# A change to a kernel

A Trainium2 kernel in raw Bass. Each change is traced through the code before it is run; then its result is given, and at the end why.

## The inputs

From the reference program:

~~~python
D_MODEL = 1024
BATCH = 1
SEQ = 256
DEPTH = 2
N_MEM = 256
D_FF = 2816
EPS = 1e-6
GLA_HEADS = 4
GLA_DK = D_MODEL // 2 // GLA_HEADS
GLA_DV = D_MODEL // GLA_HEADS
GLA_GATE_RANK = 16
GLA_GATE_TAU = 16.0
GLA_CHUNK = 64
MLA_HEADS = 8
MLA_Q_RANK = 384
MLA_KV_RANK = 256
MLA_NOPE = 128
MLA_ROPE = 64
MLA_DV = 128
ROPE_BASE = 10000.0
Q_BLOCK = 128
MEM_HEADS = 4
MEM_DH = 128
MEM_Q_WIDTH = MEM_HEADS * MEM_DH
MIX_WIDTH = D_MODEL + MEM_Q_WIDTH
GLA_WIDTHS = (GLA_HEADS * GLA_DK, GLA_HEADS * GLA_DK, GLA_HEADS * GLA_DV,
              GLA_GATE_RANK, GLA_HEADS * GLA_DV, MEM_Q_WIDTH)
GLA_IN = sum(GLA_WIDTHS)
GLA_SPLITS = tuple(int(c) for c in np.cumsum(GLA_WIDTHS)[:-1])
MLA_WIDTHS = (MLA_Q_RANK, MLA_KV_RANK, MLA_ROPE, MEM_Q_WIDTH)
MLA_IN = sum(MLA_WIDTHS)
MLA_SPLITS = tuple(int(c) for c in np.cumsum(MLA_WIDTHS)[:-1])
N_GLA = (DEPTH + 1) // 2
N_MLA = DEPTH // 2
DEPTH_2 = 1
D_MIX = D_MODEL
D_LRU = D_MIX // 2
LRU_HEADS = 8
CONV_WIDTH = 4
LRU_C = 8.0
def setup_inputs(seed=0):
    out = dict(first_inputs(seed))
    for name, value in second_inputs(seed + 1).items():
        if name != "x":
            out[name + "_2"] = value
    return out
def setup_inputs(seed=0):
    import zlib
    import numpy as np
    out = dict(_drawn_inputs(seed))
    spreads = {}
    factors = {'ffn1_norm': 3.083,
     'ffn2_norm': 3.936,
     'mem_norm': 7.709,
     'memq_norm': 8.0,
     'memk_norm': 8.0,
     'gla_out_norm': 4.093,
     'mla_q_norm': 8.0,
     'mla_kv_norm': 8.0,
     'mla_qn_norm': 8.0,
     'mla_qr_norm': 8.0,
     'mla_kn_norm': 8.0,
     'mla_kr_norm': 8.0,
     'norm1_g_2': 4.01,
     'conv_b_2': 3.542,
     'lru_ba_f_2': 29.041,
     'lru_bx_f_2': 27.014,
     'lru_ba_b_2': 33.028,
     'lru_bx_b_2': 21.443,
     'norm2_g_2': 4.974,
     'normf_g_2': 22.856}
    for name, (base, spread) in spreads.items():
        noise = np.random.default_rng([zlib.crc32(name.encode()), seed]).standard_normal(out[name].shape)
        drawn = base * np.exp(spread * noise) if base else spread * noise
        out[name] = __import__('jax').numpy.asarray(drawn.astype(out[name].dtype))
    for name, factor in factors.items():
        out[name] = (out[name] * factor).astype(out[name].dtype)
    return out
~~~

## The kernel

This version passes the check below. Parts that the changes do not touch are left out, as marked.

~~~python
from contextlib import ExitStack
import concourse.bass as bass
from concourse import mybir
import numpy as np
ALU = mybir.AluOpType
ACT = mybir.ActivationFunctionType
AX = mybir.AxisListType
F32 = mybir.dt.float32
F32R = mybir.dt.float32r
BF16 = mybir.dt.bfloat16
I32 = mybir.dt.int32
P = 128
D = 1024
KD = D // P
T = 256
# ... lines 16 to 18 left out
HALF = 512
# ... lines 20 to 23 left out
GH, GDK, GDV, GRANK, GC = 4, 128, 256, 16, 64
# ... lines 25 to 34 left out
NE, CAP, FE = 16, 32, 2048
# ... lines 36 to 39 left out
SLOT = 2048
# ... lines 41 to 50 left out
NVA = _pack([("ffn1", 16), ("ffn2", 16), ("mix", 16), ("mem", 16), ("norm1", 8), ("norm2", 8), ("gla_b", 4),
             ("memq", 2), ("memk", 2), ("mlaq", 3), ("mlakv", 2), ("qn", 1), ("kn", 1), ("kr", 1), ("qr", 1),
             ("conv_w", 16), ("conv_b", 4)])
NVB = _pack([("ba_f", 4), ("ba_b", 4), ("bx_f", 4), ("bx_b", 4), ("lam_f", 4), ("lam_b", 4)])
C_ID, C_ONES, C_BLK, C_ROT, C_CAUSAL, C_GMASK, C_IOTA, C_PIDX, C_EPS, C_MEAN, C_SEL, C_PART = 0, 128, 256, 384, 512, 640, 768, 800, 801, 802, 930, 947
NCONST = 979
# ... lines 57 to 94 left out
def program(nc, A, out):
    ctx = ExitStack()
    with ctx:
        def sem(name):
            return ctx.enter_context(nc.semaphore(name))
        def place(name, n):
            at = -(-nc.sbuf_base // 32) * 32
            return ctx.enter_context(nc.sbuf_tensor(name, [P, n], F32)), at
        ARENA = 18304
        bulk, bulk_at = place("bulk", 10 * SLOT + ARENA)
        keep, keep_at = place("keep", 52736 - 10 * SLOT - ARENA)
# ... lines 106 to 120 left out
        memhat = words(KD * T).rearrange("p (k t) -> p k t", k=KD)
        memT = words(KD * T).rearrange("p (k t) -> p k t", k=KD)
        cst = words(NCONST)
        ident, ones = cst[:, C_ID:C_ID + P], cst[:, C_ONES:C_ONES + P]
        blk, rotm = cst[:, C_BLK:C_BLK + P], cst[:, C_ROT:C_ROT + P]
        causal, gmask = cst[:, C_CAUSAL:C_CAUSAL + P], cst[:, C_GMASK:C_GMASK + P].bitcast(I32)
        mean = cst[:, C_MEAN:C_MEAN + P]
        iota, pidx, epsc = cst[:, C_IOTA:C_IOTA + CAP], cst[:, C_PIDX:C_PIDX + 1], cst[:, C_EPS:C_EPS + 1]
        vec = words(NVA + NVB)
        lam8 = words(8)
        small = words(256)
# ... lines 132 to 136 left out
        rcol = small[:, 28:30]
        rounded = {}
        def hi(ap):
            n = 1
            for d in ap.shape[1:]:
                n *= d
            at = (bulk_at if ap.tensor.name == bulk.name else keep_at) + 4 * ap.offset
            key = (at, n)
            if key not in rounded:
                rounded[key] = nc.alloc_sbuf_tensor_at(f"part{at}", [P, n], F32R, offset=at)
            return bass.AP(rounded[key], 0, [[n, P]] + [list(d) for d in ap.ap[1:]])
        def as32(ap):
            return hi(ap).bitcast(F32)
        zero_bf = ctx.enter_context(nc.sbuf_tensor("zero_bf", [1, HALF], BF16))
        def vcol(name, i=0):
            base = VROW[name] + (NVA if name in ("ba_f", "bx_f", "lam_f", "ba_b", "bx_b", "lam_b") else 0)
            return vec[:, base + i:base + i + 1]
        ps = ctx.enter_context(nc.psum_tensor("ps", [P, 8, HALF], F32))
        def bank(b):
            return ps[:, b, :]
        ybank = ps[:, 4:8, :].rearrange("p (t h) n -> p t h n", t=TT)
        def yT(k):
            return ps[:, 4 + k // 2, (k % 2) * T:(k % 2 + 1) * T]
        def slot(s):
            return wall[:, s * SLOT:(s + 1) * SLOT]
# ... lines 162 to 165 left out
        def wide(b):
            w = (1, 2, None, 8, 7, 4, 6, 3, 0, 5)[b]
            if w is None:
                return keep[:, 2 * KD * T:4 * KD * T]
            return bulk[:, 2 * w * SLOT:2 * (w + 1) * SLOT]
        ident_loaded = sem("ident_loaded")
        const_loaded = sem("const_loaded")
# ... lines 173 to 178 stand in the diff
        alpha_loaded = sem("alpha_loaded")
        gout_loaded = sem("gout_loaded")
        rope_loaded = sem("rope_loaded")
        four_loaded = sem("four_loaded")
        router_loaded = sem("router_loaded")
# ... lines 184 to 189 left out
        gu_hi = sem("gu_hi")
        dn_hi = sem("dn_hi")
        gu_split = sem("gu_split")
# ... lines 193 to 218 left out
        rsum_done = sem("rsum_done")
# ... lines 220 to 228 left out
        xnT_act = sem("xnT_act")
# ... lines 230 to 233 left out
        zero_ready = sem("zero_ready")
# ... lines 235 to 304 left out
        def out_of(name):
            _, _, eng, n = where[name]
            return (act_out if eng == "act" else dve_out), n
        def tbank(name):
            return bank(where[name][1])
# ... lines 310 to 531 left out
        def w_hi(f, b, i):
            return view((9232, 0)[1 - b if f == 3 else b] + i * SLOT, SLOT)
# ... lines 534 to 547 left out
        alow_w = view(17664, KD * GRANK).rearrange("p (k c) -> p k c", k=KD)
# ... lines 549 to 574 left out
        xe = flat(memhat)[:, 3 * HALF:3 * HALF + KD * CAP].rearrange("p (k s) -> p k s", k=KD)
        eout = flat(xT)[:, 0:2 * HALF].rearrange("p (h n) -> p h n", h=2)
        E0 = 8 * SLOT
# ... lines 578 to 586 left out
        rw = cst[:, C_BLK:C_BLK + 2 * P].rearrange("p (k e) -> p k e", k=KD)
        sel, mean_part = cst[:, C_SEL:C_SEL + NE + 1], cst[:, C_PART:C_PART + CAP]
        normf = flat(memT)[:, D:2 * D]
        gain2 = small[:, 240:240 + KD]
        mhalf = small[:, 248:248 + TT]
        mem_rows = slot(8).rearrange("p (t d) -> p t d", t=TT)
# ... lines 593 to 609 left out
        def _(sp):
            def w8(w, c0, n):
                return w.rearrange("(k p) n -> p k n", p=P)[:, :, c0:c0 + n]
            def gu_loads(f, c, b):
                L, second = f // 2, f % 2
                wg, wu = [A[f"ffn{second + 1}_w_{n}"][L] for n in ("gate", "up")]
                after(sp, gu_used, f, c)
                if f % 2 and isinstance(c, int) and c == 1:
                    sp.wait_ge(wout_used, (3, CAT // 2 + 3)[f // 2])
                for i, w in enumerate((wg, wu)):
                    src = w.rearrange("(k p) n -> p k n", p=P)[:, :, bass.ds(c * CW, CW)]
                    landing = gate0_loaded if isinstance(c, int) and f == c == i == 0 else gu_ready[b]
                    sp.dma_start(slot(3 * b + i).rearrange("p (k n) -> p k n", k=KD), src).then_inc(landing, 16)
            def dn_load(f, c, b):
                wd = A[f"ffn{f % 2 + 1}_w_down"][f // 2]
                after(sp, dn_used, f, c)
                if f % 2 and isinstance(c, int) and c == 1:
                    sp.wait_ge(wout_used, (CAT // 2, CAT)[f // 2])
                src = wd.rearrange("(j p) n -> p j n", p=P)[:, bass.ds(c * 2, 2), :]
                sp.dma_start(slot(3 * b + 2).rearrange("p (j n) -> p j n", j=2), src).then_inc(dn_ready[b], 16)
            def ffn_chunk(f, c, b):
                gu_loads(f, c, b)
                dn_load(f, c, b)
            def ffn_loads(f):
# ... lines 634 to 639 stand in the diff
                    dn_load(0, 1, 1 - p)
                else:
                    ffn_chunk(f, 0, p)
                    ffn_chunk(f, 1, 1 - p)
                with sp.Fori(1, N_ODD) as i:
                    ffn_chunk(f, 2 * i, p)
                    ffn_chunk(f, 2 * i + 1, 1 - p)
                ffn_chunk(f, NCH - 1, p)
            def mix_loads(n0, n1):
                for n in range(n0, n1):
# ... lines 650 to 653 left out
                    if n >= MIX_SLOTS:
                        mix_slot_free(sp, n - MIX_SLOTS)
                    s = mslot(key)
                    if what.startswith("memkv"):
                        dst, src = s.rearrange("p (k n) -> p k n", k=KD), w8(A["mem_w_kv"][int(what[-1])], i * CW, CW)
                    elif what == "gla":
                        dst, src = s.rearrange("p (k n) -> p k n", k=KD), w8(A["gla_w_in"][0], i, CW)
                    elif what == "mla":
                        dst, src = s.rearrange("p (k n) -> p k n", k=KD)[:, :, 0:i[1]], w8(A["mla_w_in"][0], i[0], i[1])
                        if i[1] < CW:
                            sp.dma_start(s.rearrange("p (k n) -> p k n", k=KD)[:, :, i[1]:CW],
                                         w8(A["mla_w_in"][0], i[0] + P, ROPE)).then_inc(mix_ready[n % MIX_SLOTS], 16)
                    elif what == "uq":
# ... lines 667 to 670 left out
                        for dst, c, width in parts[:-1]:
                            src = w8(A["mla_w_uq"][0], i * 384 + c, width)
                            sp.dma_start(dst, src).then_inc(mix_ready[n % MIX_SLOTS], 16)
                        dst, c, width = parts[-1]
                        src = w8(A["mla_w_uq"][0], i * 384 + c, width)
                    elif what == "ukv":
                        dst = s.rearrange("p (k n) -> p k n", k=2)
                        src = w8(A["mla_w_ukv"][0], i * D, D)
                    elif what == "win2":
                        dst, src = s.rearrange("p (k n) -> p k n", k=KD), w8(A["w_in_2"], i * CW, CW)
                    elif what == "wout2":
                        dst = s.rearrange("p (j n) -> p j n", j=2)
                        src = A["w_out_2"].rearrange("(c j p) n -> c p j n", p=P, j=2)[i]
                    else:
                        dst = s.rearrange("p (j n) -> p j n", j=2)
                        src = A["w_out"][int(what[-1])].rearrange("(c j p) n -> c p j n", p=P, j=2)[i]
                    sp.dma_start(dst, src).then_inc(mix_ready[n % MIX_SLOTS], 16)
            def expert_load(e, i, n):
                w = A[("w_gate_2", "w_up_2", "w_down_2")[i // 4]]
                w = w[bass.ds(e, 1)].rearrange("a k n -> (a k) n") if not isinstance(e, int) else w[e]
                if i < 8:
                    src = w.rearrange("(p k) n -> p (k n)", p=P)[:, (i % 4) * 2 * SLOT:(i % 4 + 1) * 2 * SLOT]
                else:
                    src = w.rearrange("(j p b) n -> j p (b n)", j=NJ, p=P)[i - 8]
                sp.dma_start(wide(wide_of(n)), src).then_inc(moe_ready[wide_of(n)], 16)
            sp.dma_start(ident, A["const"][:, C_ID:C_ID + P]).then_inc(ident_loaded, 16)
            for t in range(TT):
                sp.dma_start(xn[:, t, :], A["x"][0][t * P:(t + 1) * P, :]).then_inc(x_loaded[t], 16)
# ... lines 699 to 702 left out
            sp.dma_start(rope_t, A["rope"]).then_inc(rope_loaded, 16)
# ... lines 704 to 706 left out
            sp.wait_ge(gu_used, NFFN * NCH)
            for i, key in enumerate(LATE):
                sp.dma_start(mslot(key).rearrange("p (k n) -> p k n", k=KD), w8(A["w_in_2"], key[1] * CW, CW)).then_inc(late_loaded[i], 16)
            mix_loads(NMLA + 5, len(mix_slots))
            sp.wait_ge(dn_used, NFFN * NCH)
            for i in range(12):
                if i == 0:
                    sp.wait_ge(tile_done, done("fo3"))
                if i == 2:
                    sp.wait_ge(lru_in, 1)
                if i == 3:
                    sp.wait_ge(tile_done, done("fb3"))
                if i == 4:
                    sp.wait_ge(lru_out, 2)
                if i in (5, 7):
                    sp.wait_ge(wout_used, CAT + (2, 4)[(i - 5) // 2])
                if i >= WIDES:
                    sp.wait_ge(moe_used, i - WIDES + 1)
                expert_load(0, i, i)
            with sp.Fori(0, 4) as q:
                for m in range(36):
                    sp.wait_ge(moe_used, 36 * q + 12 + m - RING + 1)
                    expert_load(3 * q + 1 + m // 12, m % 12, 12 + m)
                sp.sem_inc(moe_last, 16)
            for m in range(35):
                sp.wait_ge(moe_used, 36 * 4 + 12 + m - RING + 1)
                expert_load(13 + m // 12, m % 12, 12 + m)
            sp.wait_ge(moe_used, 36 * 4 + 12 + 35 - RING + 1)
            w = A["w_down_2"][NE - 1].rearrange("(j p b) n -> j p b n", j=NJ, p=P)[NJ - 1]
            for h, landing in ((0, moe_ready[wide_of(47)]), (1, moe_last)):
                dst = wide(wide_of(47)).rearrange("p (b n) -> p b n", b=4)[:, :, h * HALF:(h + 1) * HALF]
                sp.dma_start(dst, w[:, :, h * HALF:(h + 1) * HALF]).then_inc(landing, 16)
            for t in range(TT):
                for h, ready in ((1, out_done), (0, out_act)):
                    sp.wait_ge(ready, t + 1)
                    sp.dma_start(out[0][t * P:(t + 1) * P, h * HALF:(h + 1) * HALF],
                                 xn[:, t, h * HALF:(h + 1) * HALF]).then_inc(stored, 16)
            sp.wait_ge(stored, 32 * TT)
# ... lines 745 to 771 left out
        for p in (0, 2, 3, 1, 4, 5, 6, 7, 8, 9):
# ... lines 773 to 779 left out
            if p in (7, 8):
                task, sq_, _, *rest = pieces[-1]
# ... lines 782 to 797 left out
        def stat(at, h, i):
            return small[:, at + 8 * h + i:at + 8 * h + i + 2]
        def lru_bufs(dr):
            i_ = (ffnbuf.rearrange("p (k t) -> p k t", k=KD), memhat)[dr]
            return (memT, memhat)[dr][:, 0:CT, :], i_[:, CT:KD, :], (mixH, mixT)[dr][:, 0:CT, :], (v3(8208, CT, T), conv)[dr]
        @block.tensor
        def _(pe):
            def begin(name):
                if prev[name] is not None:
# ... lines 807 to 809 left out
            def fed(n, b):
                pe.wait_ge(xnT_dve, 4 * n + b + 1)
            def mean_square(n, to):
                pe.wait_ge(sum_done, n + 1)
                return pe.matmul(to[:, 0:T], mean, sq[:, 0:T], start=True, stop=True)
            def zero_y():
                for b in range(4, 8):
                    pe.matmul(bank(b), zero_bf[0:1, 0:P], zero_bf[0:1, :], start=True, stop=False,
                              skip_group_check=True)
            def ffn(f):
                n, p = (0, 2, 3, 5)[f], PAR[f]
                q = 1 - p
                def terms(b, i, j, k):
                    w_l, w_h = [hi(s).rearrange("p (k n) -> p k n", k=KD) for s in (slot(3 * b + i), w_hi(f, b, i))]
                    w_l, w_h = [w[:, k, j * P:(j + 1) * P] for w in (w_l, w_h)]
                    return (w_h, hi(xnT)[:, k, :]), (w_h, hi(xT_lo)[:, k, :]), (w_l, hi(xnT)[:, k, :])
                def gate_up_first(b):
                    if f:
                        pe.wait_ge(gu_split, NCH * f * 2 + 2)
                    for k in range(KD if f else 0):
                        if k % 2 == 0:
                            fed(n, k // 2)
                        for j in range(2):
                            for i in range(2):
                                y = ps[:, 2 * b + j, i * T:(i + 1) * T]
# ... lines 835 to 858 stand in the diff
                        for i in range(2):
                            if j == 0:
                                pe.wait_ge(gu_split, (c + NCH * f) * 2 + i + 1)
                            y = ps[:, 2 * b + j, i * T:(i + 1) * T]
# ... lines 863 to 868 stand in the diff
                    pe.wait_ge(hid_ready, c + NCH * f + 1)
                    w_l, w_h = [hi(s).rearrange("p (j n) -> p j n", j=2) for s in (slot(3 * b + 2), w_hi(f, b, 2))]
                    for d in range(KD):
                        for j in range(2):
                            wl, wh = [w[:, j, d * P:(d + 1) * P] for w in (w_l, w_h)]
                            h_h, h_l = hi(hid)[:, b, j, :], hi(hid_lo)[:, b, j, :]
                            for m, (w_, h_) in enumerate(((wh, h_h), (wh, h_l), (wl, h_h))):
                                ins = pe.matmul(yT(d), w_, h_, start=(first and d % 2 == j == m == 0),
                                                stop=(last and j == 1 and m == 2), skip_group_check=True)
                        if last and d in (1, 3, 5):
# ... lines 879 to 887 stand in the diff
                    down(2 * i - 1, q)
                    gate_up(2 * i + 1, q)
                    down(2 * i, p)
                gate_up(NCH - 1, p)
                down(NCH - 2, q)
                down(NCH - 1, p, last=True)
            def mem_turn():
                pe.wait_ge(r_done, 1)
                pe.wait_ge(mem_n, 2)
                for b in range(4):
                    begin(f"mh{b}")
                    for kk in range(2):
                        for t in range(TT):
                            k = 2 * b + kk
# ... lines 902 to 909 stand in the diff
                                    start=(k == 0), stop=(k == kn - 1))
                return ins
            def weights(key, k=KD):
                pe.wait_ge(mix_split, split_no[key] + 1)
                return [hi(s).rearrange("p (k n) -> p k n", k=k) for s in (mix_hi_part(key), mslot(key))]
            XNT, MEM = (hi(xnT), hi(xT_lo)), (hi(memH), hi(memT))
# ... lines 916 to 931 left out
            def mem_kv(L, n):
                pe.wait_ge(memT_done, L + 1)
                for h in range(EH):
# ... lines 935 to 937 left out
                    if h == 2:
                        end(mean_square(n, tbank(f"R{n}")))
# ... lines 940 to 944 left out
            def piece(name):
                _, sq, _, vals, m, _ = pieces[piece_no[name]]
# ... lines 947 to 956 left out
            def head_turn(kind, h):
                tag, n, causal_, _, _, before = kind
                begin(f"{tag}.tr{h}")
                pe.wait_ge(pn_done, before + h + 1)
                for mt in range(TT):
                    for t in range(TT):
                        if causal_ and mt > t:
                            continue
                        ins = pe.transpose(tbank(f"{tag}.tr{h}")[:, mt * T + t * P:mt * T + (t + 1) * P],
                                           pp[:, h % 4, t, mt * P:(mt + 1) * P], ident)
                end(ins)
            def head_values(kind, values, h):
                tag, n, causal_, _, _, before = kind
                begin(f"{tag}.pv{h}")
                pe.wait_ge(*out_of(f"{tag}.tr{h}"))
                for mt in range(TT):
                    q0 = P if causal_ and mt else 0
                    ins = pe.matmul(tbank(f"{tag}.pv{h}")[:, q0:T], values[:, mt, h * P:(h + 1) * P],
                                    pT[:, h % 2, mt * T + q0:(mt + 1) * T], start=(mt == 0), stop=(mt == 1),
                                    skip_group_check=True)
                end(ins)
            def heads(kind, scores, values):
                n = kind[1]
                for i in range(n + 3):
                    if scores is not None and i < n:
# ... lines 982 to 1000 left out
            def project_split(L, first, last):
                for n in range(first, last):
# ... lines 1003 to 1005 left out
                    for d in range(KD):
                        for j in range(2):
                            k = 2 * s + j
                            wh, wl = [part[:, j, d * P:(d + 1) * P] for part in w]
                            c_h, c_l = [hi(c)[:, k, :] for c in (catT_hi, catT)]
                            for m, (c_, w_) in enumerate(((c_h, wh), (c_l, wh), (c_h, wl))):
                                ins = pe.matmul(yT(d), w_, c_, start=(n == 0 and d % 2 == j == m == 0),
                                                stop=(n == CAT // 2 - 1 and j == 1 and m == 2), skip_group_check=True)
# ... lines 1014 to 1016 left out
            def project_out():
                for n, s in enumerate(WOUT2):
                    pe.wait_ge(*((four_low, 2 * n + 2) if n < 2 else (lru_out, n - 1)))
                    w = weights(("wout2", s), 2)
                    for d in range(KD):
                        for j in range(2):
                            k = 2 * s + j
                            wh, wl = [part[:, j, d * P:(d + 1) * P] for part in w]
                            m_h, m_l = [hi(part)[:, k, :] for part in (mixH, mixT)]
                            for m, (m_, w_) in enumerate(((m_h, wh), (m_l, wh), (m_h, wl))):
                                ins = pe.matmul(yT(d), w_, m_, start=(n == 0 and d % 2 == j == m == 0),
                                                stop=(n == 3 and j == 1 and m == 2), skip_group_check=True)
                        if n == 3 and d in (1, 3, 5):
# ... lines 1030 to 1035 stand in the diff
                    ins = pe.transpose(yT(k)[:, t * P:(t + 1) * P], xn[:, t, k * P:(k + 1) * P], ident)
                    if t and k % 2:
                        ins.then_inc(x_turned, 1)
            ffn(0)
            mem_kv(0, 1)
            fed(1, 3)
# ... lines 1042 to 1048 left out
            for k in range(KD):
                for m, (w_, x_) in enumerate(((alow_hi, xnT), (alow_hi, xT_lo), (alow_w, xnT))):
                    ins = pe.matmul(tbank("al")[0:GRANK, 0:T], hi(w_)[:, k, :], hi(x_)[:, k, :], start=(k == m == 0),
# ... lines 1052 to 1070 left out
            for t in range(TT):
                begin(f"kd{t}")
                for h in range(GH):
                    ins = pe.transpose(tbank(f"kd{t}")[:, h * P:(h + 1) * P], kdec[:, h, t * P:(t + 1) * P], ident)
# ... lines 1075 to 1267 left out
            def logits(b):
                pe.wait_ge(x_ready, 4 * 7 + b + 1)
                for k in (2 * b, 2 * b + 1):
                    g = k % 4 * CAP
                    pe.matmul(tbank("lo")[g:g + CAP, 0:T], rw[:, k, :], xT[:, k, :], start=(k < 4), stop=False,
                              skip_group_check=True)
# ... lines 1274 to 1280 left out
            def rows_back(t, h):
                begin(f"xr{2 * t + h}")
                for k in range(4):
                    ins = pe.matmul(tbank(f"xr{2 * t + h}")[:, k * P:(k + 1) * P], xT[:, 4 * h + k, t * P:(t + 1) * P],
                                    ident, start=(k == 0), stop=False, skip_group_check=True)
# ... lines 1286 to 1322 left out
            for i, (t, m, of) in enumerate(((0, tri, 0), (1, ones, 0), (1, tri, 1))):
                ins = pe.matmul(tbank("cum")[:, t * NE:(t + 1) * NE], m, mask[:, of, :], start=(i == 0), stop=(i != 1),
                                skip_group_check=True)
# ... lines 1326 to 1329 left out
            def gather(e, first=False):
                pe.wait_ge(onehot_ready, e + 1)
                for k in range(KD):
                    for t in range(TT):
                        b = bank(2) if first and k >= KD // 2 else bank(1)
                        ins = pe.matmul(b[:, T + k * CAP:T + (k + 1) * CAP], xn[:, t, k * P:(k + 1) * P], S1[:, t, :],
                                        start=(t == 0 and k in (0, KD // 2 if first else 0)), stop=(t == TT - 1),
                                        skip_group_check=True)
# ... lines 1338 to 1340 left out
            def combine(e, h, tiles=range(TT)):
                pe.wait_ge((eo_act, eo_dve)[h], e + 1)
                for t in tiles:
                    ins = pe.matmul(ybank[:, t, h, :], pe_T[:, t, :], eout[:, h, :], start=False, stop=False,
                                    skip_group_check=True)
                    ins.then_inc(y_done if h == 0 or t == 0 else cmb_done, 1)
            def expert(e, n0, q, first=False, third=False):
                def landed_wide(i):
                    n = n0 + i
                    pe.wait_ge(moe_ready[wide_of(n)], 16 * load_turn(n) + (36 // RING * 16 * q if q is not None else 0))
# ... lines 1351 to 1418 left out
        def _(act):
# ... lines 1420 to 1424 left out
            def feed(n, late=True):
                gname, g0 = GAINS[n]
                for b in range(4):
                    act.wait_ge(x_ready, 4 * n + b + 1)
                    if late:
                        for k in (2 * b, 2 * b + 1):
                            ins = act.activation(hi(xnT)[:, k, :], xT[:, k, :], ACT.Copy, scale=vcol(gname, g0 + k))
                        ins.then_inc(xnT_act, 1)
# ... lines 1433 to 1436 left out
            def root(of):
                act.activation(rrow, of, ACT.Sqrt, bias=epsc).then_inc(r_root, 1)
            def feed_normed(n):
                gname, g0 = GAINS[n]
                for b in range(4):
                    act.wait_ge(xs_done, 4 * (1, 4).index(n) + b + 1)
                    for k in (2 * b, 2 * b + 1):
                        ins = act.activation(hi(xnT)[:, k, :], xs[:, k, :], ACT.Copy, scale=vcol(gname, g0 + k))
                    ins.then_inc(xnT_act, 1)
            def split_gu(f, c, b):
                gu_landed(act, f, c, b)
                after(act, gu_used, f, c)
                for i in range(2):
                    act.activation(hi(w_hi(f, b, i)), slot(3 * b + i), ACT.Copy).then_inc(gu_hi, 1)
            def split_dn(f, c, b):
                dn_landed(act, f, c, b)
                after(act, dn_used, f, c)
                act.activation(hi(w_hi(f, b, 2)), slot(3 * b + 2), ACT.Copy).then_inc(dn_hi, 1)
            def split_mix(key):
# ... lines 1456 to 1459 left out
                if hi_before[n] is not None:
                    mix_slot_free(act, hi_before[n])
                act.activation(hi(mix_hi_part(key)), mslot(key), ACT.Copy).then_inc(mix_hi, 1)
            def split_ahead(key):
                after_next = SPLIT_AFTER.get(key)
                if after_next is not None:
                    split_mix(after_next)
            def split_cat(L, first, last):
                for s in WOUT[L][first:last]:
                    act.activation(hi(catT_hi)[:, 2 * s:2 * s + 2, :], catT[:, 2 * s:2 * s + 2, :],
                                   ACT.Copy).then_inc(cat_hi, 1)
            def ffn(f):
                p = PAR[f]
                q = 1 - p
# ... lines 1474 to 1484 stand in the diff
                    act.wait_ge(mem_ssq, 2)
                    act.activation(small[:, 18:20], small[:, 18:20], ACT.Sqrt, bias=epsc, scale=1.0 / D).then_inc(mem_ssq, 1)
                def chunk(c, b, gu=True, dn=True):
                    act.wait_ge(ga_done, c + NCH * f + 1)
                    act.activation(gate_sb[:, b], gate_sb[:, b], ACT.Silu).then_inc(gate_done, 1)
                    if isinstance(c, int) and f == c == 0:
                        for b_ in range(4):
                            evac(f"mh{b_}", memhat[:, 2 * b_:2 * b_ + 2, :], tbank(f"mh{b_}"))
# ... lines 1493 to 1509 left out
            def evac(name, dst, src=None, func=ACT.Copy, **kw):
                if where[name][2] != "act":
                    return
                act.wait_ge(tile_done, done(name))
                src = tbank(name)[:, 0:T] if src is None else src
                act.activation(dst, src, func, **kw).then_inc(act_out, 1)
# ... lines 1516 to 1528 left out
            def piece_squares(name):
                i = piece_no[name]
                _, sq, _, vals, _, _ = pieces[i]
# ... lines 1532 to 1534 left out
                for j, (v, _) in enumerate(vals):
                    ins = act.activation(sq[:, j * n:(j + 1) * n], v, ACT.Square)
                ins.then_inc(sq_done, 1)
            def piece_log(name):
                i = piece_no[name]
                _, _, rs, vals, _, inv = pieces[i]
# ... lines 1541 to 1543 left out
                evac(name, rs[:, 0:n], tbank(name)[:, 0:n], ACT.Ln, bias=epsc, scale=inv)
            def piece_root(name):
                _, _, rs, vals, _, _ = pieces[piece_no[name]]
# ... lines 1547 to 1559 left out
            def head_exp(kind, i):
                tag, n, causal_, _, at, before = kind
# ... lines 1562 to 1567 left out
            def head_copy(kind, h):
                tag, n, causal_, _, at, before = kind
                act.wait_ge(tile_done, done(f"{tag}.tr{h}"))
                bk = tbank(f"{tag}.tr{h}")
                if causal_:
                    act.activation(pT[:, h % 2, 0:T], bk[:, 0:T], ACT.Copy)
                    act.activation(pT[:, h % 2, 3 * P:4 * P], bk[:, 3 * P:4 * P], ACT.Copy).then_inc(act_out, 1)
                else:
                    act.activation(pT[:, h % 2, :], bk, ACT.Copy).then_inc(act_out, 1)
            def heads(kind, between={}):
                n = kind[1]
                for i in range(n + 2):
                    if (i, 0) in between:
                        between[i, 0]()
                    if i < n:
                        head_exp(kind, i)
                    if (i, 1) in between:
                        between[i, 1]()
# ... lines 1586 to 1604 stand in the diff
            feed(1, late=False)
            act.wait_ge(alow_loaded, 16)
            act.activation(hi(alow_hi), alow_w, ACT.Copy).then_inc(alow_high, 1)
            act.dma_start(alpha_w[0:GRANK, :], A["gla_w_alpha"][0]).then_inc(alpha_loaded, 16)
            act.dma_start(gout, A["gla_out_norm"][0].partition_broadcast(P)).then_inc(gout_loaded, 16)
            mem_kv(0, 1)
# ... lines 1611 to 1623 left out
            link(act.activation(lam8, vec[:, NVA + 16:NVA + 24], ACT.Abs))
            act.activation(small[:, 20:28], lam8, ACT.Exp, scale=-1.0).then_inc(lam_exp, 1)
# ... lines 1626 to 1655 left out
            def gla_squares():
                for t in range(TT):
                    for h in range(GH):
# ... lines 1659 to 1661 left out
                        act.activation(gt1[:, h, :], o_rows[:, t, h * GDV:(h + 1) * GDV], ACT.Square,
                                       accum_out=small[:, 32 + 4 * t + h:33 + 4 * t + h]).then_inc(go_ssq, 1)
            def gla_root():
                act.wait_ge(go_ssq, TT * GH)
                act.activation(small[:, 32:40], small[:, 32:40], ACT.Sqrt, bias=epsc, scale=1.0 / GDV).then_inc(go_ssq, 1)
# ... lines 1667 to 1759 left out
            act.dma_start(fc, A["four"]).then_inc(four_loaded, 16)
            act.wait_ge(rw_zero, 1)
            act.dma_start(rw[:, :, 0:NE], A["w_router_2"].rearrange("(k p) e -> p k e", p=P)).then_inc(router_loaded, 16)
            act.dma_start(gain2, A["norm2_g_2"].rearrange("(p k) -> p k", k=KD)).then_inc(gain2_loaded, 16)
            act.dma_start(normf, A["normf_g_2"].partition_broadcast(P)).then_inc(normf_loaded, 16)
# ... lines 1765 to 1770 left out
            for dr in range(2):
                r_, i_, a_, b_ = lru_bufs(dr)
# ... lines 1773 to 1776 left out
            for dr in range(2):
                r_, i_, a_, b_ = lru_bufs(dr)
# ... lines 1779 to 1782 left out
            for dr in range(2):
                r_, i_, a_, b_ = lru_bufs(dr)
# ... lines 1785 to 1787 left out
            def lru_root(dr):
                b_ = lru_bufs(dr)[3]
                act.wait_ge(l_m2, dr + 1)
                act.activation(b_, b_, ACT.Sqrt, scale=-1.0).then_inc(l_root, 1)
# ... lines 1792 to 1801 left out
            for h in range(2):
                act.wait_ge(lru_full, h + 1)
                act.activation(hi(mixH)[:, 2 * h:2 * h + 2, :], gel[:, 2 * h:2 * h + 2, :], ACT.Copy).then_inc(lru_high, 1)
# ... lines 1805 to 1815 left out
            def expert(e, first):
                act.wait_ge(moe_used, 12 * e + 4)
                act.activation(esilu, bank(0), ACT.Silu).then_inc(es_done, 1)
                act.wait_ge(tr_done, 2 * e + 1)
                act.activation(ehT, bank(0), ACT.Copy).then_inc(hT_ready, 1)
# ... lines 1821 to 1823 left out
                act.activation(eout[:, 0, :], bank(2), ACT.Copy).then_inc(eo_act, 1)
# ... lines 1825 to 1828 left out
            for n, (h, t) in enumerate((h, t) for h in range(2) for t in range(TT)):
                act.wait_ge(*((cmb_done, NE) if h and t else (y_done, 3 * NE - 2 + n)))
                act.activation(xn[:, t, h * HALF:(h + 1) * HALF], ybank[:, t, h, :], ACT.Square,
                               accum_out=small[:, 16 + 2 * h + t:17 + 2 * h + t]).then_inc(ssq_done, 1)
                if h:
# ... lines 1834 to 1836 left out
                    act.activation(ssq, ssq, ACT.Sqrt, bias=small[:, 16 + t:17 + t], scale=1.0 / D).then_inc(root_done, 1)
            for t in range(TT):
                act.wait_ge(z_done, t + 1)
                act.wait_ge(r_done, NFFN + 3 + t)
                act.activation(xn[:, t, 0:HALF], xn[:, t, 0:HALF], ACT.Copy, scale=small[:, 18 + t:19 + t]).then_inc(out_act, 1)
        @block.vector
        def _(dve):
# ... lines 1844 to 1848 left out
            def low(n, b, of):
                gname, g0 = GAINS[n]
                dve.wait_ge(xnT_act, 4 * n + b + 1)
# ... lines 1852 to 1881 left out
            def split_gu(f, c, b):
                for i in range(2):
                    dve.wait_ge(gu_hi, (c + NCH * f) * 2 + i + 1)
                    dve.tensor_tensor(hi(slot(3 * b + i)), slot(3 * b + i), as32(w_hi(f, b, i)), ALU.subtract).then_inc(gu_split, 1)
            def split_dn(f, c, b):
                dve.wait_ge(dn_hi, c + NCH * f + 1)
                dve.tensor_tensor(hi(slot(3 * b + 2)), slot(3 * b + 2), as32(w_hi(f, b, 2)), ALU.subtract).then_inc(dn_split, 1)
            def split_mix(key):
                dve.wait_ge(mix_hi, split_no[key] + 1)
                dve.tensor_tensor(hi(mslot(key)), mslot(key), as32(mix_hi_part(key)), ALU.subtract).then_inc(mix_split, 1)
            def split_ahead(key):
                after_next = SPLIT_AFTER.get(key)
                if after_next is not None:
                    split_mix(after_next)
            def split_cat(L, first, last):
                for n in range(first, last):
# ... lines 1898 to 1900 left out
                    dve.tensor_tensor(hi(catT)[:, 2 * s:2 * s + 2, :], c, as32(catT_hi)[:, 2 * s:2 * s + 2, :],
                                      ALU.subtract).then_inc(cat_split, 1)
            def lambdas():
                dve.wait_ge(lam_exp, 1)
                y, s_, s2, pl = small[:, 20:28], small[:, 200:208], small[:, 208:216], small[:, 216:224]
# ... lines 1906 to 1915 left out
                link(dve.scalar_tensor_tensor(out=pl, in0=vec[:, NVA + 16:NVA + 24], scalar=0.0, in1=pl, op0=ALU.min,
                                              op1=ALU.add))
                dve.tensor_scalar(lam8, pl, LRU_C, None, ALU.mult).then_inc(lam_done, 1)
            def ffn(f):
                n, p = (0, 2, 3, 5)[f], PAR[f]
                q = 1 - p
# ... lines 1922 to 1927 stand in the diff
                    dve.wait_ge(gu_used, c + NCH * f + 1)
                    dve.tensor_tensor(gate_sb[:, b], ps[:, 2 * b:2 * b + 2, 0:T], r2, ALU.mult).then_inc(ga_done, 1)
                    dve.tensor_tensor(up_sb, ps[:, 2 * b:2 * b + 2, T:2 * T], r2, ALU.mult).then_inc(gu_free, 1)
                    dve.wait_ge(gu_free, c + NCH * f + 1)
                    dve.wait_ge(gate_done, c + NCH * f + 1)
                    dve.tensor_tensor(gate_sb[:, b], gate_sb[:, b], up_sb, ALU.mult).then_inc(hid_full, 1)
                    after(dve, dn_used, f, c)
                    dve.wait_ge(hid_full, c + NCH * f + 1)
                    dve.tensor_copy(hi(hid)[:, b], gate_sb[:, b]).then_inc(hid_hi, 1)
# ... lines 1937 to 1943 stand in the diff
                        split_dn(f, c + 1, 1 - b)
                chunk(0, p)
                chunk(1, q)
                if f == 3:
                    lambdas()
                with dve.Fori(1, N_ODD - 1) as i:
# ... lines 1950 to 1957 left out
                    for i in range(2):
                        split_mix((("memkv0", None, "memkv1", "win2")[f], i))
            def mem_rows_normed():
                dve.wait_ge(mem_ssq, 3)
                link(dve.reciprocal(small[:, 18:20], small[:, 18:20]))
# ... lines 1963 to 1970 stand in the diff
                dve.wait_ge(tile_done, done(name))
                dve.tensor_copy(dst, tbank(name)[:, 0:T] if src is None else src).then_inc(dve_out, 1)
            def mem_kv(L, n):
                for h in range(EH):
                    if h % 2 == 0:
# ... lines 1976 to 1983 left out
            def norm_pieces(names):
                for name in names:
                    i = piece_no[name]
                    _, _, rs, vals, _, _ = pieces[i]
# ... lines 1988 to 2015 left out
            def heads(kind, between={}):
                n = kind[1]
                for i in range(n + 3):
                    if i < n:
                        head_max(kind, i)
                    if 1 <= i <= n:
                        head_norm(kind, i - 1)
                    if i >= 3:
                        head_out(kind, i - 3)
                    if (i, 1) in between:
# ... lines 2026 to 2034 stand in the diff
                take(1, b, 0.5)
            dve.wait_ge(alow_high, 1)
            dve.tensor_tensor(hi(alow_w), alow_w, as32(alow_hi), ALU.subtract).then_inc(alow_split, 1)
            mem_kv(0, 1)
            for w, c0, dst in (("q", 0, q_T), ("k", 512, k_T)):
# ... lines 2040 to 2064 left out
            decay = small[:, 224:240]
# ... lines 2066 to 2171 left out
            def squares(name):
                i = piece_no[name]
                _, sq_, _, vals, _, _ = pieces[i]
# ... lines 2175 to 2287 left out
            def one_minus_square(dr):
                r_, i_, a_, b_ = lru_bufs(dr)
# ... lines 2290 to 2295 left out
            def recurrence(dr):
                r_, i_, a_, b_ = lru_bufs(dr)
# ... lines 2298 to 2345 left out
            for h in range(2):
                k = slice(2 * h, 2 * h + 2)
                dve.wait_ge(lru_high, h + 1)
                dve.tensor_tensor(hi(mixT)[:, k, :], gel[:, k, :], as32(mixH)[:, k, :], ALU.subtract).then_inc(lru_out, 1)
# ... lines 2350 to 2357 left out
            dve.tensor_reduce(small[:, 40:42], both[:, :, 0:NE], AX.X, ALU.max, negate=True).then_inc(dve_out, 1)
            dve.wait_ge(*out_of("ls"))
            dve.wait_ge(r_done, NFFN + 2)
            dve.tensor_tensor(small[:, 40:42], small[:, 40:42], rcol, ALU.mult).then_inc(r_max, 1)
# ... lines 2362 to 2366 left out
            w_, src = work[0:NE, :], tbank("aft")[0:NE, 0:T]
# ... lines 2368 to 2392 left out
            def expert(e, before=True, ahead=False, own=False):
# ... lines 2394 to 2399 left out
                dve.tensor_tensor(ehid, esilu, bank(1), ALU.mult).then_inc(eh_done, 1)
# ... lines 2401 to 2406 left out
                dve.tensor_copy(flat(pe_T), bank(1)[:, 0:TT * P]).then_inc(peT_ready, 1)
# ... lines 2408 to 2410 left out
                dve.tensor_copy(eout[:, 1, :], bank(3)).then_inc(eo_dve, 1)
# ... lines 2412 to 2439 left out
        def _(pool):
            pool.memset(zero_bf[:, :], 0.0).then_inc(zero_ready, 1)
# ... lines 2442 to 2459 left out
            def mem_gain(L):
# ... lines 2461 to 2464 left out
                pool.tensor_tensor(hi(memT), memT, as32(memH), ALU.subtract).then_inc(memT_done, 1)
            norm_sum(0)
            for b in range(4):
                pool.wait_ge(*out_of(f"mh{b}"))
# ... lines 2469 to 2540 left out
NVEC = NVA + NVB + KD * GRANK
# ... lines 2542 to 2557 left out
    host.update(const=constants(), rope=rope_constants(), four=fourier_constants(), vecs=vectors(host))
# ... lines 2559 to 2567 left out
~~~

## The check

Each version is built for the chip and then run in the instruction-level simulator with its race detector on. The run must end, and the outputs must be finite and agree with the reference within bounds. A version can fail by a data race, a semaphore race, a deadlock, NaN or inf, wrong values, a read of memory that it has not written, or a refusal by the build. The simulator fills memory that was never written with NaN and refuses most reads of bytes that still belong to an earlier tile.

## Change 1, to the kernel above

~~~diff
--- before.py
+++ after.py
@@ -173,6 +173,7 @@
         x_loaded = [sem("x_loaded0"), sem("x_loaded1")]
         mem_loaded = sem("mem_loaded")
         gate0_loaded = sem("gate0_loaded")
+        gate0_half = sem("gate0_half")
         alow_loaded = sem("alow_loaded")
         alow_high = sem("alow_high")
         alow_split = sem("alow_split")
@@ -634,6 +635,8 @@
                 p = PAR[f]
                 if f == 0:
                     gu_loads(0, 0, p)
+                    sp.dma_start(cst[:, P:NCONST], A["const"][:, P:NCONST]).then_inc(const_loaded, 16)
+                    sp.dma_start(alow_w, A["vecs"][:, NVA + NVB:NVEC].rearrange("p (k c) -> p k c", k=KD)).then_inc(alow_loaded, 16)
                     gu_loads(0, 1, 1 - p)
                     dn_load(0, 0, p)
                     sp.dma_start(mem_rows, A["mem"][0].rearrange("(t p) d -> p t d", p=P)).then_inc(mem_loaded, 16)
@@ -835,24 +838,28 @@
                                 for m, (w_, x_) in enumerate(terms(b, i, j, k)):
                                     ins = pe.matmul(y, w_, x_, start=(k == i == m == 0), stop=(k == KD - 1 and m == 2),
                                                     skip_group_check=True)
-                    for m in range(0 if f else 3):
-                        for i in range(2):
-                            pe.wait_ge((gu_hi, gu_hi, gu_split)[m], i + 1)
-                            for k in range(KD):
-                                if i == 0 and k % 2 == 0:
-                                    if m == 0:
-                                        pe.wait_ge(xnT_act, k // 2 + 1)
-                                    if m == 1:
-                                        fed(n, k // 2)
-                                for j in range(2):
-                                    w_, x_ = terms(b, i, j, k)[m]
-                                    ins = pe.matmul(ps[:, 2 * b + j, i * T:(i + 1) * T], w_, x_, start=(k == i == m == 0),
-                                                    stop=(k == KD - 1 and m == 2), skip_group_check=True)
+                    for m, i in () if f else ((0, 0), (1, 0), (0, 1), (1, 1), (2, 0), (2, 1)):
+                        if m == i == 0:
+                            pe.wait_ge(gate0_half, 1)
+                        if m == 0 and i == 1:
+                            pe.wait_ge(gu_hi, 2)
+                        if m == 2:
+                            pe.wait_ge(gu_split, i + 1)
+                        for k in range(KD):
+                            if m == i == 0 and k == KD // 2:
+                                pe.wait_ge(gu_hi, 1)
+                            if m == i == 0 and k % 2 == 0:
+                                pe.wait_ge(xnT_act, k // 2 + 1)
+                            if m == 1 and i == 0 and k % 2 == 0:
+                                fed(n, k // 2)
+                            for j in range(2):
+                                w_, x_ = terms(b, i, j, k)[m]
+                                ins = pe.matmul(ps[:, 2 * b + j, i * T:(i + 1) * T], w_, x_, start=(k == i == m == 0),
+                                                stop=(k == KD - 1 and m == 2), skip_group_check=True)
                     ins.then_inc(gu_used, 1)
-                    if f == 0:
-                        pe.wait_ge(const_loaded, 16)
-                    mean_square(n, bank(4)).then_inc(rsum_done, 1)
-                def gate_up(c, b):
+                    if f:
+                        mean_square(n, bank(4)).then_inc(rsum_done, 1)
+                def gate_up(c, b, between=None):
                     if not (isinstance(c, int) and c < 2):
                         pe.wait_ge(gu_free, NCH * f + c - 1)
                     for j in range(2):
@@ -863,6 +870,8 @@
                             for k in range(KD):
                                 for m, (w_, x_) in enumerate(terms(b, i, j, k)):
                                     ins = pe.matmul(y, w_, x_, start=(k == m == 0), stop=(k == KD - 1 and m == 2))
+                            if between is not None and i == 0:
+                                between[j]()
                     ins.then_inc(gu_used, 1)
                 def down(c, b, first=False, last=False):
                     pe.wait_ge(dn_split, c + NCH * f + 1)
@@ -879,9 +888,13 @@
                             ins.then_inc(y_bank, 1)
                     ins.then_inc(dn_used, 1)
                 gate_up_first(p)
-                gate_up(1, q)
+                def first_mean():
+                    pe.wait_ge(const_loaded, 16)
+                    mean_square(0, bank(4)).then_inc(rsum_done, 1)
+                gate_up(1, q, between=None if f else (first_mean, mem_turn))
                 if f == 0:
-                    mem_turn()
+                    for b in range(4):
+                        pe.wait_ge(*out_of(f"mh{b}"))
                 down(0, p, first=True)
                 with pe.Fori(1, N_ODD) as i:
                     gate_up(2 * i, p)
@@ -902,8 +915,6 @@
                             ins = pe.transpose(tbank(f"mh{b}")[:, kk * T + t * P:kk * T + (t + 1) * P],
                                                mem_rows[:, t, k * P:(k + 1) * P], ident)
                     end(ins)
-                for b in range(4):
-                    pe.wait_ge(*out_of(f"mh{b}"))
             def turned_out(name, w, c0, src, kn):
                 for k in range(kn):
                     ins = pe.matmul(tbank(name)[:, 0:T], w[:, k, c0:c0 + P], src[:, k, :],
@@ -1030,6 +1041,8 @@
                             ins.then_inc(y_bank, 1)
                     ins.then_inc(wout_used, 1)
             pe.wait_ge(ident_loaded, 16)
+            for _ in range(4):
+                pe.matmul(bank(0)[:, 0:P], ident, ident, start=True, stop=True)
             for t in range(TT):
                 pe.wait_ge(x_loaded[t], 16)
                 for k in range(KD):
@@ -1474,11 +1487,12 @@
                 split_gu(f, 1, q)
                 split_dn(f, 0, p)
                 if f == 0:
+                    act.wait_ge(const_loaded, 16)
+                    act.activation(small[:, 251:252], epsc, ACT.Sqrt)
                     act.wait_ge(mem_loaded, 16)
                     for t in range(TT):
                         act.activation(memT[:, 4 * t:4 * t + 4, :], mem_rows[:, t, :], ACT.Square,
                                        accum_out=small[:, 18 + t:19 + t]).then_inc(mem_ssq, 1)
-                    act.wait_ge(const_loaded, 16)
                 act.wait_ge(rsum_done, f + 1)
                 root(bank(4)[:, 0:T])
                 if f == 0:
@@ -1586,19 +1600,20 @@
                     if i >= 2:
                         head_copy(kind, i - 2)
             act.dma_start(vec, A["vecs"][:, 0:NVA + NVB]).then_inc(vec_loaded, 16)
+            act.wait_ge(zero_ready, 1)
+            act.activation(small[0:1, 250:251], zero_bf[0:1, 0:1], ACT.Copy)
             act.wait_ge(vec_loaded, 16)
             gname, g0 = GAINS[0]
             for b in range(4):
+                if b == 3:
+                    act.wait_ge(gate0_loaded, 16)
+                    act.activation(hi(w_hi(0, 0, 0))[:, SLOT // 2:SLOT], slot(0)[:, SLOT // 2:SLOT], ACT.Copy).then_inc(gu_hi, 1)
                 act.wait_ge(x_ready, b + 1)
                 for k in (2 * b, 2 * b + 1):
                     ins = act.activation(hi(xnT)[:, k, :], xT[:, k, :], ACT.Copy, scale=vcol(gname, g0 + k))
                 ins.then_inc(xnT_act, 1)
-            act.wait_ge(gate0_loaded, 16)
-            act.activation(hi(w_hi(0, 0, 0)), slot(0), ACT.Copy).then_inc(gu_hi, 1)
             gu_landed(act, 0, 0, 0)
             act.activation(hi(w_hi(0, 0, 1)), slot(1), ACT.Copy).then_inc(gu_hi, 1)
-            act.dma_start(cst[:, P:NCONST], A["const"][:, P:NCONST]).then_inc(const_loaded, 16)
-            act.dma_start(alow_w, A["vecs"][:, NVA + NVB:NVEC].rearrange("p (k c) -> p k c", k=KD)).then_inc(alow_loaded, 16)
             for b in range(4):
                 squares(b)
             ffn(0)
@@ -1922,6 +1937,8 @@
                 split_gu(f, 1, q)
                 split_dn(f, 0, p)
                 inverse(n).then_inc(r_done, 1)
+                if f == 0:
+                    mem_rows_normed()
                 dve.wait_ge(r_done, f + 1)
                 def chunk(c, b, gu=True, dn=True):
                     r2 = rrow.unsqueeze(1).broadcast_to([P, 2, T])
@@ -1937,7 +1954,8 @@
                     dve.wait_ge(hid_hi, c + NCH * f + 1)
                     dve.tensor_tensor(hi(hid_lo)[:, b], gate_sb[:, b], as32(hid)[:, b], ALU.subtract).then_inc(hid_ready, 1)
                     if isinstance(c, int) and f == c == 0:
-                        mem_rows_normed()
+                        for b_ in range(4):
+                            evac(f"mh{b_}", memhat[:, 2 * b_:2 * b_ + 2, :], tbank(f"mh{b_}"))
                     if gu:
                         split_gu(f, c + 2, b)
                     if dn:
@@ -1963,8 +1981,6 @@
                 for t in range(TT):
                     dve.tensor_scalar(mem_rows[:, t, :], mem_rows[:, t, :], small[:, 18 + t:19 + t], None,
                                       ALU.mult).then_inc(mem_n, 1)
-                for b in range(4):
-                    evac(f"mh{b}", memhat[:, 2 * b:2 * b + 2, :], tbank(f"mh{b}"))
             def evac(name, dst, src=None):
                 if where[name][2] != "dve":
                     return
@@ -2026,9 +2042,12 @@
                         between[i, 1]()
             for b in range(4):
                 take(0, b, None)
+            dve.wait_ge(gate0_loaded, 16)
+            dve.tensor_copy(hi(w_hi(0, 0, 0))[:, 0:SLOT // 2], slot(0)[:, 0:SLOT // 2]).then_inc(gate0_half, 1)
             dve.wait_ge(vec_loaded, 16)
             for b in range(4):
                 low(0, b, xT)
+            dve.wait_ge(gate0_half, 1)
             split_gu(0, 0, 0)
             ffn(0)
             for b in range(4):
~~~

### Trace

1. Hunks in order.
- H1: new semaphore `gate0_half`.
- H2: the `cst[:, P:NCONST]` and `alow_w` loads move to SP, after `gu_loads(0, 0, p)`.
- H3: for f=0, `gate_up_first` runs (m,i) in the order (0,0),(1,0),(0,1),(1,1),(2,0),(2,1) with new waits; `mean_square` stays here only for f>0; `gate_up` gains `between`.
- H4: `between[j]()` is called after the i=0 group.
- H5: `first_mean` (bank 4) and `mem_turn` run inside `gate_up(1, q)`; the `mh` waits go before `down(0)`.
- H6: those waits leave `mem_turn`.
- H7: four `ident` matmuls into bank 0.
- H8: ACT waits on `const_loaded` earlier; Sqrt into `small[:, 251:252]`.
- H9: ACT Copy into `small[0:1, 250:251]`; ACT copies only the upper half of `w_hi(0,0,0)`; two DMAs leave ACT.
- H10 to H12: `mem_rows_normed()` moves before chunk 0; the DVE `mh` evacs move into chunk 0.
- H13: DVE copies the lower half of `w_hi(0,0,0)`, increments `gate0_half`, waits on it.

2. Halves of the gate weight. SLOT=2048, viewed as k=8 by n=256, so columns 0:1024 are k=0..3 (DVE) and 1024:2048 are k=4..7 (ACT). Does PE read a half early? Group (0,0) waits `gate0_half` 1 before k=0 and `gu_hi` 1 at k=4. ACT's first `gu_hi` increment sits on the upper-half copy, so both reads are covered. Group (0,1) waits `gu_hi` 2, the slot 1 copy. Groups (2,0),(2,1) wait `gu_split` 1 and 2. `gu_hi` still receives two increments for chunk 0. DVE's `split_gu(0,0,0)` overwrites `slot(0)` after `dve.wait_ge(gate0_half, 1)` and `gu_hi` 1, which cover both readers of the slot. The slice of `hi(...)` is an F32R SBUF output of `tensor_copy`, the form of `tensor_copy(hi(hid)[:, b], ...)`; byte offset 4096 is aligned.

3. Accumulation bits in chunk 0. `start=(k == i == m == 0)` fires once per bank j, in the first group. Group (0,1) is the first to touch columns 256:512, whose bits that start cleared. The Trainium skill, PSUM page, states that a matmul without the first flag overwrites where the bit is clear and adds where set. The sums come out right. Group (1,0) waits `fed` at k=0,2,4,6; `xnT_dve` depends on `xnT_act` and `vec_loaded`, neither of which needs PE beyond the transposes.

4. H7. The matmuls write bank 0 columns 0:128 after `ident_loaded`; the next writer is PE with a start flag, and no other engine reads bank 0 before `gu_used` 1. No conflict.

5. New ACT writes. `small[0:1, 250]` reads `zero_bf` after `zero_ready` 1; `small[:, 251]` reads `epsc` after `const_loaded` 16. Printed users end at `mhalf` = 248:250. Lines 132 to 136 are left out.

6. Moved loads. Each has its own semaphore and a single DMA. `alow_w` is `view(17664, 128)`, clear of `w_hi` at 0..6144 and 9232..15376, and ACT waits `alow_loaded`. PE waits `const_loaded` in `first_mean`. Readers of `cst` that formerly followed the DMA by ACT order still needed the semaphore; the ACT wait now comes earlier.

7. Order inside `gate_up(1, q)` on PE, f=0: j=0,i=0 group; `first_mean`; j=0,i=1 group (waits `gu_split` 4); j=1,i=0 group; `mem_turn`; j=1,i=1 group; `gu_used` becomes 2. `mem_turn` waits `r_done` 1 and `mem_n` 2. Can these arrive before `gu_used` 2?
- ACT `ffn(0)`: `split_gu(0,1)`, `split_dn(0,0)`, Squares, `root` after `rsum_done` 1, Sqrt giving `mem_ssq` 3. For c<2 `after` cannot need `gu_used` 2, since chunk 1's matmuls need that split. `rsum_done` 1 comes from `first_mean`, which needs `gu_split` 3 (`split_gu(0,1)` on ACT then DVE) and `sum_done` 1 (pool, after `squares`). All precede it without a cycle.
- DVE: `split_gu`, `split_dn`, `inverse` gives `r_done` 1, then `mem_rows_normed` waits `mem_ssq` 3 and gives `mem_n` 2. No wait on PE beyond `rsum_done`.
These waits are all met.

8. Evacuation inside `mem_turn`. `begin(mh b)` waits on `prev[name]`; lines 807 to 809 and the `where` table are left out. If mh2 or mh3 reused the bank of mh0 or mh1, PE would wait on an evac. The evacs now sit in chunk 0: DVE needs `gu_used` 1, `gate_done` 1; ACT evacs follow its Silu of chunk 0 and need only `tile_done`. Neither needs `gu_used` 2, so even with reuse the chain resolves: ACT Silu precedes its evacs, DVE needs only that Silu. No cycle.

9. Banks of `mh`. Chunk 0 occupies banks 2p,2p+1 and chunk 1 banks 2q,2q+1, together 0..3. If an `mh` tile lay in banks 0..3, transposes in the middle of chunk 1 would destroy sums of chunk 0 or chunk 1. The printed lines point to banks 4..7: `mem_turn` waits `r_done` 1, which follows the `root` read of bank 4, and PE waits for all four evacs before `down(0, first=True)`, which writes `yT` in banks 4..7. In the passing version `mem_turn` ran after `gate_up(1)` with no wait on `gu_free` printed in it, while chunk 1 was unread, which banks 0..3 could not survive. The bank assignment itself is not printed.

10. Bits in chunk 1. Each group uses `start=(k == m == 0)` and finishes before `between[j]()`. The i=1 start clears bits only, after i=0 has closed. Bank 4 writes leave banks 0..3 alone.

11. Counter order. `dve_out` and `act_out` counts follow trace order. The DVE evacs moved from `mem_rows_normed` in chunk 0 to the same point in chunk 0, so their place among `dve_out` increments is unchanged. `tile_done` increments for mh0..3 remain the first on PE.

12. `mem_rows_normed` neighbours. It writes `small[:, 18:20]` after `mem_ssq` 3 (two Squares, one Sqrt), with `link` before use, and scales `mem_rows` after ACT's Squares read it. PE reads `mem_rows` after `mem_n` 2. The following `dve.wait_ge(r_done, 1)` still guards `rrow`. Does bank 4 see ACT's `root` read and a transpose together? `r_done` 1 follows `r_root`, which orders them.

13. `gate0_half` has one increment and two waiters at value 1. `gate0_loaded` is one DMA of 16 with a new second waiter. ACT's wait on it at b=3 delays `xnT_act` 4 but depends only on SP. The semaphore count grows by one against the 256 on the core, of which some are reserved; the total is not printed.

14. Weighing. No printed line shows an unordered access, a cycle or a wrong sum. The riskiest new access is PE's read of the DVE-written half of `w_hi(0,0,0)`, closed by `pe.wait_ge(gate0_half, 1)`, with DVE's own reread closed by `dve.wait_ge(gate0_half, 1)`. Residual risk lies in the unprinted `mh` banks and `small[250:252]`. The version should pass.

Verdict before the run: it passes the check (chance of passing: 77 in 100).

### Result

The version passed the check. It also gave the right result on a Trainium2 chip.

## Why change 1 passed

A near version failed with a data race:

~~~text
RaceCondition: Single-core race (core 0)
WRITE(keep) without proper synchronization with prior op WRITE(keep) which is Activation instruction #2, but this WRITE is only synchronized with Activation instructions through #0.
Prior Instruction I-7797 : ACT Activation wait:S[zero_ready]>=1 out=[dt.float32@keep_set+13462:[[13952, 1], [1, 1]]] in=[dt.bfloat16@zero_bf_set:[[512, 1], [1, 1]], 0, 1, 0] func=ActivationFunctionType.Copy 
Current Instruction I-7825 : ACT Activation wait:S[const_loaded]>=16 out=[dt.float32@keep_set+13462:[[13952, 128], [1, 1]]] in=[dt.float32@keep_set+13089:[[13952, 128], [1, 1]], 0, 1, 0] func=ActivationFunctionType.Sqrt 
~~~

From that version to this one:

~~~diff
--- before.py
+++ after.py
@@ -1489,5 +1489,5 @@
                 if f == 0:
                     act.wait_ge(const_loaded, 16)
-                    act.activation(small[:, 46:47], epsc, ACT.Sqrt)
+                    act.activation(small[:, 251:252], epsc, ACT.Sqrt)
                     act.wait_ge(mem_loaded, 16)
                     for t in range(TT):
@@ -1602,5 +1602,5 @@
             act.dma_start(vec, A["vecs"][:, 0:NVA + NVB]).then_inc(vec_loaded, 16)
             act.wait_ge(zero_ready, 1)
-            act.activation(small[0:1, 46:47], zero_bf[0:1, 0:1], ACT.Copy)
+            act.activation(small[0:1, 250:251], zero_bf[0:1, 0:1], ACT.Copy)
             act.wait_ge(vec_loaded, 16)
             gname, g0 = GAINS[0]
~~~

The change adds two ACT instructions whose outputs no printed line reads: `act.activation(small[0:1, 250:251], zero_bf[0:1, 0:1], ACT.Copy)` and `act.activation(small[:, 251:252], epsc, ACT.Sqrt)`. What keeps them right is that they write different columns, 250 and 251, both past `mhalf = small[:, 248:248 + TT]`.

In the near version both wrote column 46. The message names that pair: I-7797, the Copy after `zero_ready`, and I-7825, the Sqrt after `const_loaded`, both with output `keep_set+13462`, overlapping on partition 0. None of the waits that ACT passes before the Sqrt, its own on a DMA included, proves an earlier ACT compute instruction complete, so the message finds it synchronized with Activation instructions only through #0 while the Copy is #2.

The rule comes from the message: two writes to the same SBUF bytes need a wait or an explicit drain between them, even on one engine. The Trainium skill, PSUM page, calls the ScalarE queue strict FIFO. No chip run of the near version is shown, and lines 132 to 136 are left out, so harm there is unclear.

The other exposed place, the split copy of `w_hi(0, 0, 0)`, is closed by `pe.wait_ge(gate0_half, 1)`, `pe.wait_ge(gu_hi, 1)` at k=4, `dve.wait_ge(gate0_half, 1)` and DVE's wait on `gu_hi` in `split_gu`.

The trace in hindsight. Step 2 closed the split weight copy. One clause of step 9 is false: it says banks 0..3 could not have survived `mem_turn` in the earlier version, but there `mem_rows_normed()` ran inside DVE's chunk 0 after `dve.wait_ge(gu_free, c + NCH * f + 1)`, so `mem_n` 2 followed the reads of chunk 0's two banks and only chunk 1's two banks were ruled out. Step 5 named columns 250 and 251 and checked them against other users, but never against each other, which is the pair the near version's message names. Steps 5, 7, 8, 9 and 11 rested on left-out lines: the `small` names, `after`, `begin`, the `where` table and earlier `tile_done` increments. Step 9 inferred banks 4..7 for the `mh` tiles. The pass settles that `small[250:252]` raises no race, that `mem_turn` inside `gate_up(1, q)` neither deadlocks nor spoils chunk 1, and that the added semaphore fits. The bank numbers stay unprinted.

To carry over. When a raw Bass change adds throwaway instructions that write a scratch word, check their outputs against each other as well as against named users. Two such writes to the same SBUF bytes on one engine, with no wait or explicit drain between them, are reported as a race.
